# A change to a kernel

A Trainium2 kernel in raw Bass. Each change is traced through the code before it is run; then its result is given, and at the end why.

## The inputs

From the reference program:

~~~python
D_MODEL = 1024
BATCH = 1
SEQ = 256
DEPTH = 1
CHUNK = 64
MIX_WIDTH = D_MODEL
POOL_WIDTH = D_MODEL // 2
POOL_GROUPS = 4
POOL_GROUP_DIM = POOL_WIDTH // POOL_GROUPS
POOL_WINDOWS = (2, 4, 8, 16)
GDN_WIDTH = MIX_WIDTH - POOL_WIDTH
GDN_HEADS = 4
GDN_HEAD_DIM = GDN_WIDTH // GDN_HEADS
CONV_WIDTH = 4
D_FF = 4 * D_MODEL
EPS = 1e-6
IN_WIDTH = POOL_WIDTH + 4 * GDN_WIDTH + 2 * GDN_HEADS
DEPTH_2 = 2
N_MIXERS = 2
N_LAYERS_A = (DEPTH_2 + 1) // 2
N_LAYERS_B = DEPTH_2 // 2
SGU_BLOCK = 128
SGU_WIDTH = 2 * D_MODEL
SGU_GROUPS = 16
SGU_GROUP_DIM = SGU_WIDTH // SGU_GROUPS
RWKV_HEAD_DIM = 64
RWKV_HEADS = D_MODEL // RWKV_HEAD_DIM
DECAY_LORA = 64
AAA_LORA = 64
MV_LORA = 32
GATE_LORA = 128
FFN_HIDDEN = 4 * D_MODEL
RMS_EPS = 1e-6
LN_EPS = 1e-5
GN_EPS = 64e-5
_drawn_inputs = setup_inputs
def setup_inputs(seed=0):
    out = dict(first_inputs(seed))
    for name, value in second_inputs(seed + 1).items():
        if name != "x":
            out[name + "_2"] = value
    return out
def setup_inputs(seed=0):
    import zlib
    import numpy as np
    out = dict(_drawn_inputs(seed))
    spreads = {}
    factors = {'norm_mix': 2.822,
     'gdn_norm': 6.502,
     'norm_mlp': 3.088,
     'sgu_b_in_2': 4.931,
     'sgu_ln_g_2': 3.876,
     'sgu_ln_b_2': 8.0,
     'rwkv_w_lora_a_2': 8.0,
     'rwkv_w_lora_b_2': 8.0,
     'rwkv_a0_2': 5.141,
     'rwkv_ln_g_2': 5.074,
     'rwkv_ln_b_2': 8.0}
    for name, (base, spread) in spreads.items():
        noise = np.random.default_rng([zlib.crc32(name.encode()), seed]).standard_normal(out[name].shape)
        drawn = base * np.exp(spread * noise) if base else spread * noise
        out[name] = __import__('jax').numpy.asarray(drawn.astype(out[name].dtype))
    for name, factor in factors.items():
        out[name] = (out[name] * factor).astype(out[name].dtype)
    return out
~~~

## The kernel

This version passes the check below. Parts that the changes do not touch are left out, as marked.

~~~python
from contextlib import ExitStack
import concourse.bass as bass
import numpy as np
from concourse import mybir
F32 = mybir.dt.float32
F32R = mybir.dt.float32r
ALU = mybir.AluOpType
ACT = mybir.ActivationFunctionType
AX_X = mybir.AxisListType.X
P = 128
T = 256
D = 1024
# ... lines 13 to 22 left out
RH, RN = 16, 64
LN_EPS = 1e-5
GN_EPS = 64e-5
UNIT = 2048
RING = 4
# ... lines 28 to 33 left out
U_LORA = U_FFN2 + 4 * FCH
U_RKV = U_LORA
U_WO = U_RKV + 12
U_FFN3 = U_WO + 4
# ... lines 38 to 53 left out
for _name, _n in [
    ("ident", P), ("upper", P), ("upper_strict", P), ("neg_upper_strict", P), ("lower_strict", P),
# ... lines 56 to 60 left out
def constant_matrices():
    i = np.arange(P)[:, None]
    j = np.arange(P)[None, :]
    m = {
        "ident": i == j, "upper": i <= j, "upper_strict": i < j,
# ... lines 66 to 70 left out
        "heads": i // RN == j // RN,
# ... lines 72 to 80 left out
        self.engine, self.semaphore, self.n = engine, semaphore, 0
# ... lines 82 to 90 left out
def build_on(ctx, nc, dram, out, last_phase):
# ... lines 92 to 99 left out
    raw = [sb(f"raw{s}", [P, UNIT]) for s in range(RING)]
# ... lines 101 to 120 left out
    banks = ctx.enter_context(nc.psum_tensor("banks", [P, 4096], F32))
    bank = [banks[:, 512 * b:512 * b + 512] for b in range(8)]
    def carve(start, *shape):
        n = int(np.prod(shape))
        assert start + n <= ARENA, (start, n, ARENA)
        v = arena[:, start:start + n]
        if len(shape) == 2:
            v = v.rearrange("p (a b) -> p a b", b=shape[1])
        elif len(shape) == 3:
            v = v.rearrange("p (a b c) -> p a b c", b=shape[1], c=shape[2])
        return v
# ... lines 132 to 149 left out
    lo_done = sem("unit_low")
    w_used = sem("unit_used")
# ... lines 152 to 199 left out
    MX.ET, MX.R = carve(7256, 8, P), carve(7256, 8, P)
# ... lines 201 to 208 left out
    MX.Kd, MX.S = carve(14424, 4, P), carve(14936, 4, P)
# ... lines 210 to 278 left out
    RW = Buffers()
    RW.H = carve(0, KT, T + 1)
    RW.V = carve(0, KT, T)
    RW.XS = carve(2056, KT, T)
    RW.XK = carve(10248, KT, T)
    RW.w0, RW.lb = over_hid[:, 0:D], over_hid[:, D:2 * D]
    RW.g_lb = carve(5128, D)
    RW.IP = carve(6152, KT, CH, P)
    RW.HW = carve(6152, T)
    RW.K = carve(8200, KT, T)
    RW.sq = carve(0, KT, T)
    RW.prev = [carve(4104 + T * i, T) for i in range(2)]
    RW.A = carve(10248, KT, T)
    RW.LD = carve(12296, CH, D)
    RW.R = carve(12296, KT, T)
    RW.PC = carve(14344, KT, CH, P + 1)
    RW.HG = carve(16408, T)
    RW.a = over_hid[:, :].rearrange("p (a b) -> p a b", b=T)
    RW.la_raw = arena[:, 12288:14336]
    RW.la_sc = [carve(4104 + 4096 * i, KT, 2 * P) for i in range(2)]
    RW.omm, RW.omka, RW.kk1k = carve(16664, 48), carve(16712, 8), carve(16720, 8)
    RW.pz, RW.stats, RW.mv, RW.rs = (carve(16728, 8), carve(16736, 8, 6), carve(16784, 8, 2), carve(16800, 8, 1))
    second = lambda s, h: raw[s][:, 1024 * h:1024 * h + 1024].rearrange("p (a b) -> p a b", b=P)
# ... lines 302 to 310 stand in the diff
    MX.part = RW.Z[:].rearrange("p a b -> p (a b)")
# ... lines 312 to 322 stand in the diff
    C_DECAY = float(np.exp(-0.5))
    la_in, lora_in, g_lb_in = sem("lora_first_in"), sem("lora_in"), sem("gate_lora_in")
    la_scaled, la_hi_done, la_lo_done = sem("lora_scaled"), sem("lora_high"), sem("lora_low")
    la_mixed = sem("lora_by_token")
    h_ready, xs_part, xs_done, h_edge = (sem(n) for n in ("rwkv_input", "mix_part", "mixed", "rwkv_input_edge"))
    act_used = sem("activation_used")
    lora_ps, lora_h = sem("lora_in_psum"), sem("lora_hidden")
    yw_ps, yw_sum, ld_done = sem("decay_in_psum"), sem("decay_sum"), sem("decay_sigmoid")
    cum_ps, cum_done = sem("decay_cumulated_in_psum"), sem("decay_exp")
    ag_ps, ag_done = sem("gate_a_in_psum"), sem("gate_a")
    k_taken, r_taken, v_taken = sem("keys_taken"), sem("receptance_taken"), sem("values_taken")
    ks_done, kn_ps, kn_max, kn_done = (sem(n) for n in (
        "key_squares", "key_norms_in_psum", "key_norms_guarded", "key_norm_scales"))
    key_done, scaled = sem("keys_done"), sem("inverse_decayed")
    vt_ps, vt_done = sem("values_by_token_in_psum"), sem("values_by_token")
    bon, bon_ps, bon_done = sem("bonus_products"), sem("bonus_in_psum"), sem("bonus")
    rec_ps, rec_sb, rhs_ps = sem("recurrence_in_psum"), sem("recurrence_taken"), sem("first_sides_in_psum")
    pair_ps, diag_done = sem("l_in_psum"), sem("diagonals_taken")
    base_chain, base_done = sem("base_chain"), sem("base_inverted")
    l_masked, wide_w, wide_wt = sem("l_by_level"), sem("w_spread"), sem("wt_spread")
    w_corner = sem("w_corner_cleared")
    a_ready, rhs_done = sem("removal_keys"), sem("first_sides")
    tok_done, gn_done = sem("keys_by_token"), sem("group_norm_scales")
    tail_ps, tail_act, tail_sb = sem("tail_in_psum"), sem("tail_copied"), sem("tail_taken")
    yt_ps, out_done, z_taken = sem("outputs_by_channel"), sem("outputs"), sem("states")
    PE_TAIL = ["SA0", "TOK", "Z", "RHS1", "SA1", "Y"]
    ACT_TAIL = ["SA0", "TOK", "RHS1", "SA1"]
    SB_TAIL = ["STATS", "YN"]
    ps_at = lambda q, name: len(PE_TAIL) * q + PE_TAIL.index(name) + 1
    act_at = lambda q, name: len(ACT_TAIL) * q + ACT_TAIL.index(name) + 1
    sb_at = lambda q, name: len(SB_TAIL) * q + SB_TAIL.index(name) + 1
    rec_at = lambda q, name, m: 6 * q + 2 * ["AK", "RK", "RB"].index(name) + m + 1
    TAIL = lambda p: (bank[4], bank[5]) if p < 3 else (bank[6], bank[7])
# ... lines 356 to 358 left out
    def _(sp):
        def load(u, s, srcs, i=None, i_step=0):
            if i is None:
                if u >= RING:
                    sp.wait_ge(lo_done, u - RING + 1)
            else:
                sp.wait_ge(lo_done, i * i_step + (u - RING + 1))
            for dst, src in srcs:
                sp.dma_start(dst, src).then_inc(landed[s], 16)
        def inner(u, view, c):
            s = u % RING
            load(u, s, [(raw[s][:, :].rearrange("p (k n) -> p k n", k=KT), view[:, :, c * 256:c * 256 + 256])])
        def outer(u, view, k):
            s = u % RING
            load(u, s, [(two(raw[s][:, :]), view[:, k:k + 2, :])])
        def mlp(j, after_loop=lambda: None):
            up, down = ffn_v[j]
# ... lines 376 to 384 stand in the diff
                sp.wait_ge(tail_ps, ps_at(3, "Y"))
            def chunk(i):
                for q in range(4):
                    u = u0 + 2 + q
                    s = u % RING
                    if q < 2:
                        load(u, s, [(raw[s][:, :].rearrange("p (k n) -> p k n", k=KT),
                                     up[:, :, bass.ds(i * 512 + (512 + q * 256), 256)])], i, 4)
                    else:
                        load(u, s, [(two(raw[s][:, :]), down[:, bass.ds(i * 4 + (q - 2) * 2, 2), :])], i, 4)
            if j == 1 and on["rwkv"]:
                chunk(0)
                load_lora_first()
            with sp.Fori(1 if j == 1 and on["rwkv"] else 0, FCH - 1) as i:
# ... lines 399 to 402 left out
        def load_sgu():
            sp.wait_ge(x_done, X_MIX + 4)
            for dst, src in ((SG.ws[:], dram["w_s_t"]), (SG.bv[:], every(dram["sgu_b_in_2"][0:1, SGU_E:])),
                             (SG.T[:].rearrange("p a b -> p (a b)"), every(dram["sgu_b_s_2"].rearrange("a g i -> a (g i)")))):
                sp.dma_start(dst, src).then_inc(sgu_in, 16)
        def load_lora_first():
            sp.wait_ge(x_done, X_SGU + 4)
            v = RW.la_raw.rearrange("p (k n) -> p k n", k=KT)
            for dst, name in ((v[:, :, 0:64], "rwkv_w_lora_a_2"), (v[:, :, 64:P], "rwkv_a_lora_a_2"),
                              (v[:, :, P:2 * P], "rwkv_g_lora_a_2")):
                sp.dma_start(dst, by_k(dram[name][0])).then_inc(la_in, 16)
        for h in range(2):
            sp.dma_start(x[:, 4 * h:4 * h + 4, :],
                         dram["x_t"].rearrange("(k p) t -> p k t", p=P)[:, 4 * h:4 * h + 4, :]).then_inc(x_in[h], 16)
        for j, c in enumerate(IN_COLS):
            if j < 2:
                for t in range(2):
                    sp.dma_start(half_of(raw[j], t), w_in_v[:, :, c * 256 + t * P:c * 256 + t * P + P])\
# ... lines 421 to 423 left out
            if j == 2:
                sp.dma_start(cm[:], dram["constants"]).then_inc(cm_in, 16)
# ... lines 426 to 429 left out
        if on["sgu"]:
            for c in range(8):
                u, g, half = U_SGU + c, c // 2, c % 2
                load(u, u % RING, [(raw[u % RING][:, :].rearrange("p (k n) -> p k n", k=4),
# ... lines 434 to 440 left out
        if on["rwkv"]:
            for q in range(3):
                for c in range(4):
                    inner(U_RKV + 4 * q + c, rkv_v[(1, 0, 2)[q]], c)
                    if (q, c) == (0, 3):
                        sp.wait_ge(w_used, U_LORA)
                        for dst, src in ((RW.lb[0:64, :], dram["rwkv_w_lora_b_2"][0]),
                                         (RW.w0, every(dram["rwkv_w0_2"][0:1, :])),
                                         (RW.lb[64:P, :], dram["rwkv_a_lora_b_2"][0])):
                            sp.dma_start(dst, src).then_inc(lora_in, 16)
                    elif (q, c) == (1, 1):
                        sp.wait_ge(lora_ps, 1)
                        sp.dma_start(RW.g_lb[:], dram["rwkv_g_lora_b_2"][0]).then_inc(g_lb_in, 16)
            for c in range(4):
                inner(U_WO + c, wo_v, c)
# ... lines 456 to 459 left out
        for c in range(4):
            sp.wait_ge(x_done, n_out + c + 1)
            sp.dma_start(out.rearrange("(k p) t -> p k t", p=P)[:, 2 * c:2 * c + 2, :],
                         x[:, 2 * c:2 * c + 2, :]).then_inc(stored, 16)
        sp.wait_ge(stored, 64)
    @block.gpsimd
    def _(pool):
# ... lines 467 to 489 left out
        pool.tensor_tensor(MX.AT[:], MX.ET[:], over(cmat("upper"), 8), ALU.mult).then_inc(decay_mask, 1)
# ... lines 491 to 517 left out
        if on["rwkv"]:
# ... lines 519 to 529 left out
            pool.wait_ge(w_used, U_WO)
            pool.memset(RW.W6[0:32, :, 32:64], 0.0).then_inc(w_corner, 1)
    @block.scalar
    def _(act):
        chain = Chain(act, act_chain)
        def high(u, i=None):
# ... lines 536 to 538 left out
            if i is None:
                act.wait_ge(landed[s], landed_value(u))
                if u >= RING:
                    act.wait_ge(w_used, u - RING + 1)
            else:
                act.wait_ge(landed[s], i * 16 + landed_value(u))
                act.wait_ge(w_used, i * 4 + (u - RING + 1))
            nc.scalar.activation(whi[s][:], raw[s][:], ACT.Copy).then_inc(hi_done, 1)
# ... lines 547 to 561 left out
        def high_half(j, t):
            act.wait_ge(landed[j] if t else half_landed[j], 16)
            nc.scalar.activation(half_of(whi[j], t), half_of(raw[j], t), ACT.Copy).then_inc(hi_done if t else hi_half, 1)
# ... lines 565 to 683 left out
        for g in range(NPOOL):
            act.wait_ge(pool_ps, g // 2 + 1)
            if g == 0:
                act.wait_ge(w_used, 10)
# ... lines 688 to 692 left out
        for h in range(2):
            act.wait_ge(step_ps, 5 + h)
            nc.scalar.activation(MX.R[:].rearrange("p (a c) b -> p a (c b)", a=4)[:, 2 * h:2 * h + 2, :],
# ... lines 696 to 706 left out
        def mlp(j):
            u0, xd, h0 = FFN_U[j], FFN_X[j], FFN_H[j]
            for k in range(KT):
                act.wait_ge(x_done, xd + k // 2 + 1)
                if j == 0:
                    act.wait_ge(*((out_used, k + 1) if k < KT - 1 else (w_used, u0)))
                elif j == 1:
                    if k == 0:
                        act.wait_ge(w_used, U_SGO)
                elif k in (0, 6):
                    act.wait_ge(*((wo_done, 1) if k == 0 else (w_used, u0)))
# ... lines 718 to 723 left out
            def relu(i, s):
                act.wait_ge(w_used, i * 4 + (u0 - 2 + s + 1))
                act.wait_ge(h_lo, i * 2 + (h0 - 2 + s + 1))
                nc.scalar.activation(FB.r[:, 2 * s:2 * s + 2, :], two(bank[s][:]), ACT.Relu).then_inc(relu_done, 1)
            def square(i, s):
                act.wait_ge(relu_done, i * 2 + (16 * j + s + 1))
                if not (type(i) is int and i == 0):
                    act.wait_ge(w_used, i * 4 + (u0 + s + 1))
                nc.scalar.activation(hid_hi[:, 2 * s:2 * s + 2, :], FB.r[:, 2 * s:2 * s + 2, :], ACT.Square)\
                    .then_inc(h_hi, 1)
            for s in range(2):
                act.wait_ge(w_used, u0 + s + 1)
# ... lines 736 to 768 left out
        if on["sgu"]:
# ... lines 770 to 790 left out
            def gated_high(q):
                act.wait_ge(y_done, q + 1)
                if q >= 2:
                    act.wait_ge(w_used, U_SGO + q - 1)
# ... lines 795 to 816 left out
        if on["rwkv"]:
# ... lines 818 to 823 left out
            high(U_RKV + 2)
# ... lines 825 to 831 left out
            def mixed_high(q, k, xs):
# ... lines 833 to 835 left out
                elif q:
                    act.wait_ge(w_used, U_RKV + 4 * q)
                nc.scalar.activation(act_hi[:, k, :], xs[:, k, :], ACT.Copy).then_inc(a_hi, 1)
            def take_keys(c):
                act.wait_ge(w_used, U_RKV + c + 1)
                nc.scalar.activation(RW.K[:, 2 * c:2 * c + 2, :], two(bank[c % 2][:]), ACT.Copy).then_inc(k_taken, 1)
            def key_squares(c):
# ... lines 843 to 845 left out
                for t in range(2):
                    k = 2 * c + t
                    last = nc.scalar.activation(RW.a[:, k, :], RW.K[:, k, :], ACT.Square, scale=vcol("k_k", k))
# ... lines 849 to 857 left out
            def gate_a(c):
                act.wait_ge(ag_ps, c + 1)
                for t in range(2):
                    k = 2 * c + t
                    last = nc.scalar.activation(RW.A[:, k, :], two(bank[AG_BANKS[c]][:])[:, t, :], ACT.Sigmoid,
                                                bias=vcol("a0", k))
                last.then_inc(ag_done, 1)
            def decays(k):
                act.wait_ge(cum_ps, k + 2)
                b0 = CUM_BANKS[k]
                ps = banks[:, 512 * b0:512 * b0 + 1024].rearrange("p (k n) -> p k n", k=2)[:, :, 0:2 * (P + 1)]\
# ... lines 869 to 872 left out
            def take_values(c):
                act.wait_ge(w_used, U_RKV + 8 + c + 1)
# ... lines 875 to 879 left out
            def diagonals(q):
                act.wait_ge(pair_ps, 2 * q + 2)
                b0 = (4, 6)[q % 2]
                src = banks[:, 512 * b0:512 * b0 + 1024].rearrange("p (a b) -> p a b", a=8)
                for b in range(4):
                    rows = slice(32 * b, 32 * b + 32)
                    last = nc.scalar.activation(RW.DB[rows, :, 8 * q:8 * q + 8].rearrange("p i n -> p n i"),
# ... lines 887 to 891 left out
            high(U_RKV + 3)
# ... lines 893 to 901 left out
            high(U_RKV + 4)
# ... lines 903 to 918 left out
            high(U_RKV + 5)
# ... lines 920 to 926 left out
            high(U_RKV + 6)
            high(U_RKV + 7)
            key_scales(3)
            diagonals(0)
            high(U_RKV + 8)
            diagonals(1)
            diagonals(2)
            high(U_RKV + 9)
# ... lines 935 to 937 left out
            high(U_RKV + 10)
            high(U_RKV + 11)
            for c in range(4):
# ... lines 941 to 943 left out
                high(U_WO + c)
# ... lines 945 to 958 left out
                    last = nc.scalar.activation(dst[:, :, 32 * b:32 * b + 32],
                                                src[:, :, 8 * q:8 * q + 8].rearrange("p i n -> p n i"), ACT.Copy,
                                                scale=cm[:, CMATS["quads"][0] + b:CMATS["quads"][0] + b + 1])
                last.then_inc(done, 1)
            def spread_w(q):
                act.wait_ge(base_done, 1)
                if q:
                    act.wait_ge(inv_x_ps, XD + 2 * q)
                else:
                    act.wait_ge(w_used, U_WO)
                w = RW.WWB[:, :, 8 * q:8 * q + 8].rearrange("p i n -> p n i")
                nc.scalar.activation(RW.W5[:], w, ACT.Copy).then_inc(wide_w, 1)
                for b in range(2):
                    rows = slice(32 * b, 32 * b + 32)
# ... lines 973 to 980 stand in the diff
            def copied(p, name, dst, src):
                act.wait_ge(tail_ps, ps_at(p, name))
                nc.scalar.activation(dst, src, ACT.Copy).then_inc(tail_act, 1)
            four = lambda ap: ap.rearrange("p (a b) -> p a b", a=4)
            copy_sa0 = lambda p: copied(p, "SA0", RW.SA[:, 0:4, :], four(TAIL(p)[1][:, 0:T]))
            copy_tok = lambda p: copied(p, "TOK", RW.tok[:], four(TAIL(p)[0][:]))
            copy_rhs1 = lambda p: copied(p, "RHS1", RW.RHS[:, 4:8, :], four(TAIL(p)[0][:, 0:T]))
            copy_sa1 = lambda p: copied(p, "SA1", RW.SA[:, 4:8, :], four(TAIL(p)[0][:, T:2 * T]))
            def copy_rhs0(q):
                act.wait_ge(rhs_ps, q + 1)
                nc.scalar.activation(RW.RHS[:, 0:4, :], four(bank[6][:, 0:T]), ACT.Copy).then_inc(rhs_done, 1)
            def group_norm_scale(p):
                act.wait_ge(tail_sb, sb_at(p, "STATS"))
                rsqrt_of_sums(RW.rs, RW.mv[:, :, 1:2], 1.0, GN_EPS).then_inc(gn_done, 1)
            def output_high(ks):
                for k in ks:
# ... lines 997 to 1006 stand in the diff
                    copy_sa0(p)
                    copy_tok(p)
                if q < 3:
                    spread_w(q + 1)
                copy_rhs0(q)
                if q:
                    copy_rhs1(p)
                    copy_sa1(p)
                if q < 3:
                    spread_wt(q + 1)
                    if q:
                        group_norm_scale(p)
            output_high((0, 1))
            copy_sa0(3)
# ... lines 1021 to 1039 left out
    def _(dve):
        chain = Chain(dve, dve_chain)
        def low(u, i=None):
            s = u % RING
            dve.wait_ge(hi_done, u + 1 if i is None else i * 4 + (u + 1))
            nc.vector.tensor_tensor(wlo[s][:], raw[s][:], f32(whi[s][:]), ALU.subtract).then_inc(lo_done, 1)
# ... lines 1046 to 1059 left out
        def low_half(j, t):
            dve.wait_ge(hi_done if t else hi_half, j + 1)
            nc.vector.tensor_tensor(half_of(wlo[j], t), half_of(raw[j], t), half_of(f32(whi[j][:]), t), ALU.subtract)\
                .then_inc(lo_done if t else lo_half, 1)
# ... lines 1064 to 1070 left out
        def take_pre(i):
            j = CONV_UNITS[i]
            dve.wait_ge(w_used, U_IN + j + 1)
# ... lines 1074 to 1090 left out
        def take_pool(j):
            dve.wait_ge(w_used, U_IN + j + 1)
            nc.vector.tensor_tensor(MX.pu[:, 2 * (j - 4):2 * (j - 4) + 2, 16:T + 16], two(bank[j % 2][:]), rB2,
                                    ALU.mult).then_inc(proj_out, 1)
        def take_z(j):
            dve.wait_ge(w_used, U_IN + j + 1)
            nc.vector.tensor_tensor(MX.z[:, 2 * (j - 8):2 * (j - 8) + 2, :], two(bank[j % 2][:]), rB2, ALU.mult)\
                .then_inc(z_done, 1)
        def add_level(l):
            for h in range(2):
                hs = slice(4 * h, 4 * h + 4)
                dve.wait_ge(inv_d_ps, 2 * l + h + 1)
                if l:
                    dve.wait_ge(inv_wt, 2 * (l - 1) + h + 1)
                else:
                    dve.wait_ge(mx_wide, 1)
                nc.vector.tensor_tensor(MX.WT[:, hs, :], MX.WT[:, hs, :],
                                        bank[4 + h][:].rearrange("p (a b) -> p a b", a=4), ALU.add).then_inc(inv_wt, 1)
# ... lines 1109 to 1181 left out
        add_level(0)
# ... lines 1183 to 1197 left out
        add_level(1)
# ... lines 1199 to 1201 left out
        add_level(2)
# ... lines 1203 to 1226 left out
        for h in range(4):
            last = nc.vector.scalar_tensor_tensor(MX.R[:, h, :], bank[6][:, h * P:h * P + P], s[10][:, 0, h:h + 1],
# ... lines 1229 to 1267 left out
        for c in range(4):
            residual(c, OUT_BANKS[c], w_used, U_OUT)
# ... lines 1270 to 1364 left out
        def accumulated(a0, c, u_end):
            if c < 3:
                dve.wait_ge(acc_ps, a0 + c + 1)
            else:
                dve.wait_ge(w_used, u_end)
        if on["ffn1"]:
            mlp(0, lambda c: gating_low(c - 1) if c and on["sgu"] else None)
        if on["sgu"]:
# ... lines 1373 to 1404 left out
            for g in range(4):
# ... lines 1406 to 1411 left out
                dve.wait_ge(w_used, U_SGU + 2 * g + 2)
# ... lines 1413 to 1431 left out
            def gate(q):
                s = q % 2
                dve.wait_ge(sp_ps, q + 1)
                if q >= 2:
                    dve.wait_ge(h_hi, H_SGU + q - 1)
                for t in range(2):
                    g = 2 * q + t
                    chain.add(nc.vector.scalar_tensor_tensor(
                        two(SG.y[s][:, t, :]), two(two(bank[6 + s][:])[:, t, :]), vcol("sgu_ln_g", g),
                        over(SG.T[:, g, :], 2), ALU.mult, ALU.add))
                chain.settle()
                dve.wait_ge(u_act, 2 * q + 2)
                nc.vector.tensor_tensor(SG.y[s][:], SG.y[s][:], SG.U[:, 2 * q:2 * q + 2, :], ALU.mult).then_inc(y_done, 1)
                dve.wait_ge(h_hi, H_SGU + q + 1)
                dve.wait_ge(y_done, q + 1)
                nc.vector.tensor_tensor(hid_lo[:, 2 * s:2 * s + 2, :], SG.y[s][:], f32(hid_hi[:, 2 * s:2 * s + 2, :]),
                                        ALU.subtract).then_inc(h_lo, 1)
            for c in range(8):
                dve.wait_ge(w_used, U_SGU + 8 + c + 1)
# ... lines 1451 to 1466 left out
                if c in (5, 6):
                    gate(c - 5)
            low(U_SGU + 19)
            for q in range(1, 8):
                if q > 1:
                    gate(q)
# ... lines 1473 to 1484 left out
        if on["rwkv"]:
# ... lines 1486 to 1499 left out
            def take_receptance(c):
                dve.wait_ge(w_used, U_RKV + 4 + c + 1)
                dve.wait_ge(cum_done, 2 * c + 2)
                nc.vector.tensor_tensor(by_chunk(RW.R[:, 2 * c:2 * c + 2, :]), by_chunk(two(bank[c % 2][:])),
                                        RW.PC[:, 2 * c:2 * c + 2, :, 1:P + 1], ALU.mult).then_inc(r_taken, 1)
            def keys(c):
                cs = slice(2 * c, 2 * c + 2)
                av, kv, bv = (by_chunk(v[:, cs, :]) for v in (RW.a, RW.K, RW.A))
# ... lines 1508 to 1510 left out
                for t in range(2):
                    k = 2 * c + t
                    chain.add(nc.vector.scalar_tensor_tensor(RW.a[:, k, :], RW.K[:, k, :], RW.kk1k[:, k:k + 1],
# ... lines 1514 to 1516 left out
                for t in range(2):
                    k = 2 * c + t
                    chain.add(nc.vector.tensor_scalar(RW.KF[:, t, :], RW.A[:, k, :], vcol("k_a", k),
                                                      RW.omka[:, k:k + 1], ALU.mult, ALU.add))
                chain.settle()
                nc.vector.tensor_tensor(RW.K[:, cs, :], RW.K[:, cs, :], RW.KF, ALU.mult).then_inc(key_done, 1)
                chain.add(nc.vector.tensor_tensor(RW.A[:, cs, :], RW.A[:, cs, :], RW.a[:, cs, :], ALU.mult))
# ... lines 1524 to 1530 left out
            def bonus_products(q):
                dve.wait_ge(scaled, 2 * q + 2)
                if q:
                    dve.wait_ge(bon_ps, q)
                for t in range(2):
                    k = 2 * q + t
                    last = nc.vector.scalar_tensor_tensor(RW.BON[:, t, :], RW.R[:, k, :], vcol("r_k", k),
                                                          RW.K[:, k, :], ALU.mult, ALU.mult)
                last.then_inc(bon, 1)
            def bonus(q):
                dve.wait_ge(bon_ps, q + 1)
                dve.wait_ge(vt_ps, q + 1)
                v = RW.V[:, 2 * q:2 * q + 2, :]
                nc.vector.tensor_tensor(v, v, two(bank[7][:]), ALU.mult).then_inc(bon_done, 1)
# ... lines 1545 to 1552 left out
            low(U_RKV + 2)
# ... lines 1554 to 1561 left out
            low(U_RKV + 3)
# ... lines 1563 to 1567 left out
            low(U_RKV + 4)
# ... lines 1569 to 1572 left out
            low(U_RKV + 5)
# ... lines 1574 to 1579 left out
            low(U_RKV + 6)
            low(U_RKV + 7)
# ... lines 1582 to 1585 left out
            low(U_RKV + 8)
# ... lines 1587 to 1594 left out
            take_receptance(2)
            low(U_RKV + 9)
            dve.wait_ge(diag_done, 4)
            dve.wait_ge(key_done, 4)
            base.add(nc.vector.transpose(arena[:, 6152:7176], arena[:, 4104:5128]))
            base.settle()
            for j in range(NB - 1):
                if j in BASE_LOWS:
                    low(BASE_LOWS[j])
                if j == 6:
                    take_receptance(3)
                shape = [P, NB - 1 - j, j + 1]
                tmp = RW.part[:, 0:shape[1] * shape[2]].rearrange("p (a b) -> p a b", b=j + 1)
                base.add(nc.vector.tensor_tensor(tmp, RW.LB[:, j + 1:, j:j + 1].broadcast_to(shape),
                                                 RW.WB[:, j:j + 1, 0:j + 1].broadcast_to(shape), ALU.mult))
# ... lines 1610 to 1624 stand in the diff
                                            ALU.mult).then_inc(rec_sb, 1)
            def take_l(q):
                src = banks[:, 1024:2048].rearrange("p (a b) -> p a b", a=8)
                dve.wait_ge(pair_ps, 8 + 2 * q + 2)
                if q:
                    dve.wait_ge(inv_x_ps, XD + 2 * q)
# ... lines 1631 to 1636 stand in the diff
                dve.wait_ge(inv_d_ps, XD + 2 * q + l + 1)
                if l == 0:
                    for b in (0, 64):
                        ins = nc.vector.tensor_copy(WT[b:b + 32, :, b + 32:b + 64], eight(bank[1][b:b + 32, 0:T]))
                else:
                    ins = nc.vector.tensor_copy(WT[0:64, :, 64:P], eight(bank[1][0:64, :]))
                ins.then_inc(inv_wt, 1)
            def take_state(p):
                dve.wait_ge(tail_ps, ps_at(p, "Z"))
                for t in range(2):
                    last = nc.vector.scalar_tensor_tensor(RW.Z[:, t, :], TAIL(p)[1][:, T + t * P:T + t * P + P],
                                                          RW.pz[:, 2 * p + t:2 * p + t + 1], cmat("heads"), ALU.mult,
                                                          ALU.mult)
                last.then_inc(z_taken, 1)
            by_head = lambda p: TAIL(p)[1][:].rearrange("p (a b) -> p a b", a=8)
            def statistics(p):
                dve.wait_ge(tail_ps, ps_at(p, "Y"))
# ... lines 1654 to 1659 left out
            def normalise(p):
                dve.wait_ge(gn_done, p + 1)
                for n in range(8):
                    last = nc.vector.tensor_scalar(RW.YN[p % 2][:, n, :], by_head(p)[:, n, :], RW.mv[:, n, 0:1],
                                                   RW.rs[:, n, :], ALU.subtract, ALU.mult)
                last.then_inc(tail_sb, 1)
            def gate(p):
                dve.wait_ge(yt_ps, p + 1)
                cs = slice(2 * p, 2 * p + 2)
                for t in range(2):
                    k = 2 * p + t
                    chain.add(nc.vector.tensor_scalar(RW.R[:, k, :], two(TAIL(p)[1][:])[:, t, :], vcol("rwkv_ln_g", k),
                                                      vcol("rwkv_ln_b", k), ALU.mult, ALU.add))
                chain.settle()
                chain.add(nc.vector.tensor_tensor(RW.R[:, cs, :], RW.R[:, cs, :], RW.V[:, cs, :], ALU.add))
                chain.settle()
                nc.vector.tensor_tensor(RW.R[:, cs, :], RW.R[:, cs, :], two(TAIL(p)[0][:]), ALU.mult).then_inc(out_done, 1)
            def output_low(ks):
                for k in ks:
# ... lines 1679 to 1706 stand in the diff
            take_state(3)
            output_low((2, 3))
            statistics(2)
            normalise(2)
            gate(2)
            output_low((4, 5))
            statistics(3)
            normalise(3)
            gate(3)
            output_low((6, 7))
            residual(0, 0, w_used, U_WO)
            residual(1, 1, w_used, U_WO)
            if on["end"]:
                low(U_FFN3)
                mlp_low(2, 0)
            residual(2, 2, w_used, U_WO)
            if on["end"]:
                mlp_low(2, 1)
            residual(3, 3, w_used, U_WO)
# ... lines 1726 to 1738 left out
    def _(pe):
# ... lines 1740 to 1743 left out
        def project(u, b, a0=None):
            s = u % RING
            h, l = (w[s][:, :].rearrange("p (k n) -> p k n", k=KT) for w in (whi, wlo))
            pe.wait_ge(lo_done, u + 1)
# ... lines 1748 to 1754 left out
            last.then_inc(w_used, 1)
            return last
        def quarter(u, b, n):
            s = u % RING
            h, l = (w[s][:, :].rearrange("p (k n) -> p k n", k=KT) for w in (whi, wlo))
            if n == 0:
                pe.wait_ge(lo_done, u + 1)
# ... lines 1762 to 1766 left out
            if n == 3:
                ins.then_inc(w_used, 1)
        def project_by_tile(u, b, tile_used, a0=None):
            s = u % RING
            h, l = (w[s][:, :].rearrange("p (k n) -> p k n", k=KT) for w in (whi, wlo))
            pe.wait_ge(lo_done, u + 1)
            for k in range(KT):
# ... lines 1774 to 1778 left out
                ins.then_inc(tile_used if k < KT - 1 else w_used, 1)
# ... lines 1780 to 1793 left out
        def first(j, between=None):
            h, l = (w[j][:, :].rearrange("p (k n) -> p k n", k=KT) for w in (whi, wlo))
            for t in range(2):
                pe.wait_ge(lo_done if t else lo_half, j + 1)
# ... lines 1798 to 1805 left out
            ins.then_inc(w_used, 1)
# ... lines 1807 to 1845 left out
        for m in range(CH):
            for h in range(4):
                last = nc.tensor.matmul(bank[4 + m][:, h * P:h * P + P], MX.GS[:, 4 * m + h, :], cmat("upper"),
# ... lines 1849 to 1851 left out
        for h in range(4):
            nc.tensor.matmul(bank[7][:, h * P:h * P + P], MX.GO[:, h, :], cmat("upper"), start=True, stop=True)
        nc.tensor.matmul(bank[6][:, 20:24], cmat("upper"), MX.s[7][:, 1, :], start=True, stop=True)
# ... lines 1855 to 1950 left out
        for h in range(4):
            last = nc.tensor.matmul(bank[7][:, hp(h)], MX.WT[:, 4 + h, :], MX.R[:, h, :], start=True, stop=True)
# ... lines 1953 to 1968 left out
        def mixed_out(c, ks, done=None):
            s = (U_OUT + c) % RING
            h, l = (w[s][:, :].rearrange("p (k n) -> p k n", k=KT) for w in (whi, wlo))
            pe.wait_ge(lo_done, U_OUT + c + 1)
            for k in ks:
# ... lines 1974 to 1978 left out
                if k == KT - 1:
                    ins.then_inc(w_used, 1)
                elif c == 3:
                    ins.then_inc(out_used, 1)
        Rq = MX.R[:].rearrange("p (a c) b -> p a (c b)", a=4)
# ... lines 1984 to 1993 left out
        def accumulate(u, s, i=None, first=False, last=False):
            q = u % RING
            h, l = two(whi[q][:, :]), two(wlo[q][:, :])
            pe.wait_ge(lo_done, u + 1 if i is None else i * 4 + (u + 1))
# ... lines 1998 to 2006 left out
            ins.then_inc(w_used, 1)
        def mlp(j):
            u0, h0, a0 = FFN_U[j], FFN_H[j], FFN_A[j]
            def up(u, s, i=None, first=False):
                q = u % RING
                h, l = (w[q][:, :].rearrange("p (k n) -> p k n", k=KT) for w in (whi, wlo))
                pe.wait_ge(lo_done, u + 1 if i is None else i * 4 + (u + 1))
# ... lines 2014 to 2022 left out
                ins.then_inc(w_used, 1)
# ... lines 2024 to 2042 left out
        if on["sgu"]:
# ... lines 2044 to 2059 left out
            for c in range(8):
# ... lines 2061 to 2063 left out
                pe.wait_ge(lo_done, u + 1)
# ... lines 2065 to 2078 left out
                ins.then_inc(w_used, 1)
# ... lines 2080 to 2114 left out
        if on["rwkv"]:
# ... lines 2116 to 2131 left out
            def unit(n):
# ... lines 2133 to 2135 left out
                if n % 4 < 3 or n == 11:
                    project(U_RKV + n, n % 2, a0 if n % 4 == 0 else None)
                    return
                project_by_tile(U_RKV + n, n % 2, act_used)
# ... lines 2140 to 2180 left out
            def bonus_sums(q):
                pe.wait_ge(bon, q + 1)
                pe.wait_ge(rec_sb, rec_at(q, "RB", 1))
# ... lines 2184 to 2189 left out
            def pairs(q, left, right, banks, done):
                for m in range(CH):
                    for t in range(2):
                        for e in range(2):
                            es = slice(RN * e, RN * e + RN)
                            ms, o = slice(m * P, m * P + P), (2 * m + t) * P
                            ins = nc.tensor.matmul(bank[banks[e]][:, o:o + P], left[es, 2 * q + t, ms],
                                                   right[es, 2 * q + t, ms], start=True, stop=True)
                            if m == CH - 1 and t == 1:
                                ins.then_inc(done, 1)
            def diagonal_pairs(c):
# ... lines 2201 to 2208 left out
                pairs(c, RW.A, RW.a, (4, 5) if c % 2 == 0 else (6, 7), pair_ps)
# ... lines 2210 to 2242 left out
            def v_of(q, m, h, n=1):
                o = 256 * q + RN * h
                return RW.vtok[:, m, o:o + RN * n]
# ... lines 2246 to 2263 left out
            def right_products(q, l):
                WT = RW.WTs[q % 2]
# ... lines 2266 to 2277 left out
                        ins = nc.tensor.matmul(bank[1][0:64, 64 * g:64 * g + 64], RW.X6[64:P, g, :],
                                               WT[64:P, g, 64:P], start=True, stop=True)
                ins.then_inc(inv_d_ps, 1)
            def first_sides(q):
                pe.wait_ge(rec_sb, rec_at(q, "RB", 0))
                for h, (t, e) in enumerate(HEADS):
                    ins = nc.tensor.matmul(bank[6][:, h * RN:h * RN + RN], RW.AK[q % 2][:, mat(0, t, e), :],
                                           v_of(q, 0, h), start=True, stop=True)
                ins.then_inc(rhs_ps, 1)
            def first_solution(p):
                WT, (keys, sides) = RW.WTs[p % 2], TAIL(p)
                pe.wait_ge(inv_wt, WTD + 2 * p + 2)
                pe.wait_ge(rhs_done, p + 1)
                if p == 3:
# ... lines 2292 to 2297 stand in the diff
                ins.then_inc(tail_ps, 1)
                for i, src in enumerate((RW.A, RW.K)):
                    for t in range(2):
                        o = (2 * i + t) * P
                        ins = nc.tensor.transpose(keys[:, o:o + P], src[:, 2 * p + t, 0:P], ident)
                ins.then_inc(tail_ps, 1)
            def state(p):
                pe.wait_ge(tail_act, act_at(p, "TOK"))
                for t in range(2):
                    dst = TAIL(p)[1][:, T + t * P:T + t * P + P]
                    nc.tensor.matmul(dst, RW.tok[:, t, :], RW.SA[:, 2 * t:2 * t + 2, :].rearrange("p a b -> p (a b)"),
                                     start=True, stop=False)
                    ins = nc.tensor.matmul(dst, RW.tok[:, 2 + t, :], v_of(p, 0, 2 * t, 2), start=False, stop=True)
                ins.then_inc(tail_ps, 1)
            def second_sides(p):
                AK, dst = RW.AK[p % 2], TAIL(p)[0]
                pe.wait_ge(z_taken, p + 1)
                for t in range(2):
                    nc.tensor.matmul(dst[:, t * P:t * P + P], RW.a[:, 2 * p + t, P:T], RW.Z[:, t, :], start=True,
                                     stop=True)
                    for e in range(2):
                        h = 2 * t + e
                        ins = nc.tensor.matmul(dst[:, h * RN:h * RN + RN], AK[:, mat(1, t, e), :], v_of(p, 1, h),
                                               start=False, stop=True, skip_group_check=True)
                ins.then_inc(tail_ps, 1)
            def second_solution(p):
                WT = RW.WTs[p % 2]
                pe.wait_ge(tail_act, act_at(p, "RHS1"))
                for h, (t, e) in enumerate(HEADS):
                    ins = nc.tensor.matmul(TAIL(p)[0][:, T + h * RN:T + h * RN + RN], WT[:, mat(1, t, e), :],
                                           RW.RHS[:, 4 + h, :], start=True, stop=True)
                ins.then_inc(tail_ps, 1)
            def outputs(p):
                RK, RB, y = RW.RK[p % 2], RW.RB[p % 2], TAIL(p)[1]
                for h, (t, e) in enumerate(HEADS):
                    dst, n = y[:, h * RN:h * RN + RN], mat(0, t, e)
                    nc.tensor.matmul(dst, RK[:, n, :], v_of(p, 0, h), start=True, stop=False)
                    nc.tensor.matmul(dst, RB[:, n, :], RW.SA[:, h, :], start=False, stop=True)
                pe.wait_ge(tail_act, act_at(p, "SA1"))
                for t in range(2):
                    nc.tensor.matmul(y[:, T + t * P:T + t * P + P], RW.R[:, 2 * p + t, P:T], RW.Z[:, t, :],
                                     start=True, stop=True)
                    for e in range(2):
                        h, n = 2 * t + e, mat(1, t, e)
                        dst = y[:, T + h * RN:T + h * RN + RN]
                        nc.tensor.matmul(dst, RK[:, n, :], v_of(p, 1, h), start=False, stop=False,
                                         skip_group_check=True)
                        ins = nc.tensor.matmul(dst, RB[:, n, :], RW.SA[:, 4 + h, :], start=False, stop=True,
                                               skip_group_check=True)
                ins.then_inc(tail_ps, 1)
            def outputs_by_channel(p):
                gates, y = TAIL(p)
                pe.wait_ge(tail_act, act_at(p, "SA1"))
                for t in range(2):
                    k = 2 * p + t
                    nc.tensor.matmul(gates[:, t * T:t * T + T], RW.g_lb[:, k * P:k * P + P], RW.HG[:], start=True,
                                     stop=True)
                pe.wait_ge(tail_sb, sb_at(p, "YN"))
                for t in range(2):
                    for m in range(CH):
                        o = t * T + m * P
                        src = RW.YN[p % 2][:, 4 * m + 2 * t:4 * m + 2 * t + 2, :].rearrange("p a b -> p (a b)")
                        ins = nc.tensor.transpose(y[:, o:o + P], src, ident)
                ins.then_inc(yt_ps, 1)
            pe.wait_ge(vt_done, 2)
# ... lines 2363 to 2369 stand in the diff
                left_products(q, 0)
# ... lines 2371 to 2382 stand in the diff
                if q:
                    first_solution(p)
# ... lines 2385 to 2393 stand in the diff
                bonus_sums(q)
                if q:
                    second_solution(p)
                    outputs(p)
            def project_out(c, ks):
                s = (U_WO + c) % RING
                h, l = (w[s][:, :].rearrange("p (k n) -> p k n", k=KT) for w in (whi, wlo))
                pe.wait_ge(lo_done, U_WO + c + 1)
                for t in range(2):
                    for k in ks:
                        pe.wait_ge(a_lo, A_WO + k + 1)
                        cs = slice(t * P, t * P + P)
                        ins = split_matmul(bank[c][:, t * T:t * T + T], h[:, k, cs], l[:, k, cs], act_hi[:, k, :],
                                           act_lo[:, k, :], start=k == 0 and t == 0, stop=k == KT - 1,
# ... lines 2408 to 2413 left out
            second_sides(3)
# ... lines 2415 to 2425 left out
            for c in range(4):
                project_out(c, (6, 7)).then_inc(w_used, 1)
# ... lines 2428 to 2475 left out
~~~

## The check

Each version is built for the chip and then run in the instruction-level simulator with its race detector on. The run must end, and the outputs must be finite and agree with the reference within bounds. A version can fail by a data race, a semaphore race, a deadlock, NaN or inf, wrong values, a read of memory that it has not written, or a refusal by the build. The simulator fills memory that was never written with NaN and refuses most reads of bytes that still belong to an earlier tile.

## Change 1, to the kernel above

~~~diff
--- before.py
+++ after.py
@@ -302,9 +302,9 @@
     small = lambda o, n: over_act[:, o:o + 8 * n].rearrange("p (a b) -> p a b", b=n)
     RW.W5, RW.X5, RW.L5 = small(0, 32), small(256, 32), small(512, 32)
     RW.W6, RW.X6, RW.L6 = small(1024, 64), small(1536, 64), small(2048, 64)
-    RW.AK, RW.RK = [second(0, 0), carve(6152, 8, P)], [second(0, 1), carve(7176, 8, P)]
-    RW.RB, RW.WTs = [second(3, 0), carve(14344, 8, P)], [second(3, 1), second(1, 0)]
-    RW.YN = [a.rearrange("p a b -> p (a b)")[:, 0:512].rearrange("p (a b) -> p a b", b=RN) for a in RW.RB]
+    RW.AK, RW.RK = [carve(14344, 8, P), second(3, 1)], [carve(7176, 8, P), second(0, 0)]
+    RW.RB, RW.WTs = [second(3, 0), second(0, 1)], [small(2560, P), second(2, 1)]
+    RW.YN = [raw[3][:, 0:512].rearrange("p (a b) -> p a b", b=RN), small(3584, RN)]
     RW.RHS, RW.SA = carve(15368, 8, RN), carve(15880, 8, RN)
     RW.BON = raw[2][:, 0:512].rearrange("p (a b) -> p a b", b=T)
     RW.tok, RW.Z = MX.qg, sb("state", [P, 2, P])
@@ -312,11 +312,11 @@
     NB, NM = 32, 32
     blocks = lambda v: v.rearrange("p (a b) -> p a b", b=NB)
     RW.DB, RW.LB, RW.WB = blocks(arena[:, 4104:5128]), blocks(arena[:, 6152:7176]), blocks(arena[:, 7176:8200])
-    RW.WTB, RW.WWB = RW.DB, blocks(raw[2][:, 1024:2048])
+    RW.WTB, RW.WWB = RW.DB, RW.LB
     RW.rB = RW.Z[:].rearrange("p a b -> p (a b)")
     RW.KF, RW.part = RW.tok[:].rearrange("p a b -> p (a b)").rearrange("p (a b) -> p a b", b=T), RW.Z[:].rearrange("p a b -> p (a b)")
     RW.vtok = RW.XS.rearrange("p a b -> p (a b)").rearrange("p (m n) -> p m n", m=CH)
-    BASE_LOWS = {8: U_RKV + 10, 15: U_RKV + 11, 24: U_WO}
+    BASE_LOWS = {8: U_RKV + 10, 15: U_RKV + 11}
     MIXES = [3, 4, 5, 1, 0, 2]
     CUM_BANKS = [4, 5, 2, 3, 4, 5, 2, 3]
     AG_BANKS = [6, 7, 2, 3]
@@ -376,9 +376,9 @@
             u0 = FFN_U[j]
             if j == 2:
                 sp.wait_ge(bon_ps, 4)
+                sp.wait_ge(tail_ps, ps_at(3, "SA1"))
             inner(u0, up, 0)
             if j == 2:
-                sp.wait_ge(tail_ps, ps_at(2, "Y"))
                 sp.wait_ge(out_done, 3)
             inner(u0 + 1, up, 1)
             if j == 2:
@@ -973,8 +973,8 @@
                     nc.scalar.activation(RW.W6[rows, :, rows], w[rows, :, :], ACT.Copy).then_inc(wide_w, 1)
             def spread_wt(q):
                 act.wait_ge(base_done, 2)
-                if q < 2:
-                    act.wait_ge(lo_done, U_WO + 2 * q + 2)
+                if q == 1:
+                    act.wait_ge(lo_done, U_WO + 1)
                 if q > 1:
                     act.wait_ge(tail_ps, ps_at(q - 2, "SA1"))
                 spread(RW.WTs[q % 2], RW.WTB, q, wide_wt)
@@ -997,10 +997,11 @@
                     act.wait_ge(out_done, k // 2 + 1)
                     nc.scalar.activation(act_hi[:, k, :], RW.R[:, k, :], ACT.Copy).then_inc(a_hi, 1)
             spread_w(0)
-            spread_wt(0)
             for q in range(4):
                 p = q - 1
                 take_x(q, 0)
+                if q == 0:
+                    spread_wt(0)
                 take_w(q)
                 take_x(q, 1)
                 if q:
@@ -1610,15 +1611,11 @@
                 base.settle()
                 base.add(nc.vector.tensor_tensor(RW.WB[:, j + 1:, 0:j + 1], RW.WB[:, j + 1:, 0:j + 1], tmp, ALU.add))
                 base.settle()
-            dve.wait_ge(lo_done, U_WO + 1)
             nc.vector.transpose(RW.WWB, RW.WB.rearrange("p i c -> p c i")).then_inc(base_done, 1)
-            nc.vector.transpose(RW.WTB, RW.WB).then_inc(base_done, 1)
-            low(U_WO + 1)
-            dve.wait_ge(lo_done, U_WO + 2)
             four = lambda ap: ap.rearrange("p (a b) -> p a b", a=4)
             eight = lambda ap: ap.rearrange("p (a b) -> p a b", a=8)
             def masked(q, name, dst, mask):
-                b0 = 2 if name == "RK" else 6
+                b0 = 6 if name != "RK" else 2 if q else 4
                 for m in range(CH):
                     dve.wait_ge(rec_ps, rec_at(q, name, m))
                     nc.vector.tensor_tensor(dst[:, 4 * m:4 * m + 4, :], four(bank[b0 + m][:]), over(cmat(mask), 4),
@@ -1631,6 +1628,8 @@
                 for b in (0, 64):
                     ins = nc.vector.tensor_copy(RW.L5[b:b + 32, :, :], src[b:b + 32, :, b + 32:b + 64])
                 ins.then_inc(l_masked, 1)
+                if q == 0:
+                    nc.vector.transpose(RW.WTB, RW.WB).then_inc(base_done, 1)
                 nc.vector.tensor_copy(RW.L6[0:64, :, :], src[0:64, :, 64:P]).then_inc(l_masked, 1)
             def add_level(q, l):
                 WT = RW.WTs[q % 2]
@@ -1679,28 +1678,40 @@
                     dve.wait_ge(a_hi, A_WO + k + 1)
                     nc.vector.tensor_tensor(act_lo[:, k, :], RW.R[:, k, :], f32(act_hi[:, k, :]), ALU.subtract)\
                         .then_inc(a_lo, 1)
+            dve.wait_ge(w_used, U_WO)
             take_l(0)
+            dve.wait_ge(base_done, 2)
             for q in range(4):
                 p = q - 1
+                masked(q, "AK", RW.AK[q % 2], "upper_strict")
                 if q == 0:
+                    masked(q, "RK", RW.RK[q % 2], "upper")
+                    low(U_WO)
+                    add_level(q, 0)
+                    low(U_WO + 1)
+                    add_level(q, 1)
+                    take_l(q + 1)
+                    dve.wait_ge(lo_done, U_WO + 2)
+                    masked(q, "RB", RW.RB[q % 2], "upper")
+                    bonus_products(q)
                     low(U_WO + 2)
-                    low(U_WO + 3)
-                    dve.wait_ge(lo_done, U_WO + 4)
-                masked(q, "AK", RW.AK[q % 2], "upper_strict")
-                add_level(q, 0)
-                masked(q, "RK", RW.RK[q % 2], "upper")
-                if q > 1:
-                    gate(q - 2)
-                masked(q, "RB", RW.RB[q % 2], "upper")
-                bonus_products(q)
-                add_level(q, 1)
-                if q:
+                    bonus(q)
+                    dve.wait_ge(lo_done, U_WO + 3)
+                else:
+                    add_level(q, 0)
+                    masked(q, "RK", RW.RK[q % 2], "upper")
+                    if q > 1:
+                        gate(q - 2)
+                    masked(q, "RB", RW.RB[q % 2], "upper")
+                    bonus_products(q)
+                    add_level(q, 1)
                     take_state(p)
-                if q < 3:
-                    take_l(q + 1)
-                bonus(q)
-                if q < 3:
-                    if q:
+                    if q < 3:
+                        take_l(q + 1)
+                    bonus(q)
+                    if q == 1:
+                        low(U_WO + 3)
+                    if q < 3:
                         statistics(p)
                         normalise(p)
             output_low((0, 1))
@@ -2292,6 +2303,8 @@
                     pe.wait_ge(bon_done, 4)
                 elif p:
                     pe.wait_ge(out_done, p)
+                else:
+                    pe.wait_ge(rec_sb, rec_at(0, "RK", 1))
                 for h, (t, e) in enumerate(HEADS):
                     ins = nc.tensor.matmul(sides[:, h * RN:h * RN + RN], WT[:, mat(0, t, e), :], RW.RHS[:, h, :],
                                            start=True, stop=True)
@@ -2363,7 +2376,9 @@
             pairs(0, RW.A, RW.a, (2, 3), pair_ps)
             values_by_token(3)
             pe.wait_ge(diag_done, 4)
+            pairs(0, RW.K, RW.a, (6, 7), rec_ps)
             pe.wait_ge(vt_done, 4)
+            pairs(0, RW.K, RW.R, (4, 5), rec_ps)
             pe.wait_ge(g_lb_in, 16)
             for q in range(4):
                 p = q - 1
@@ -2371,12 +2386,15 @@
                 if q:
                     pe.wait_ge(rhs_done, q)
                     pe.wait_ge(bon_done, q)
-                pairs(q, RW.K, RW.a, (6, 7), rec_ps)
+                    pairs(q, RW.K, RW.a, (6, 7), rec_ps)
                 if q > 1:
                     outputs_by_channel(q - 2)
                 right_products(q, 0)
                 pe.wait_ge(l_masked, 2 * q + 2)
-                pairs(q, RW.K, RW.R, (2, 3), rec_ps)
+                if q:
+                    pairs(q, RW.K, RW.R, (2, 3), rec_ps)
+                else:
+                    pairs(1, RW.A, RW.a, (2, 3), pair_ps)
                 left_products(q, 1)
                 pe.wait_ge(rec_sb, rec_at(q, "AK", 1))
                 pairs(q, RW.A, RW.R, (6, 7), rec_ps)
@@ -2385,9 +2403,12 @@
                 right_products(q, 1)
                 if q:
                     state(p)
-                if q < 3:
+                if 0 < q < 3:
                     pe.wait_ge(rec_sb, rec_at(q, "RK", 1))
                     pairs(q + 1, RW.A, RW.a, (2, 3), pair_ps)
+                first_sides(q)
+                if q:
+                    second_sides(p)
                 first_sides(q)
                 if q:
                     second_sides(p)
~~~

### Trace

1. The hunks in order.
- Buffers: `RW.AK`, `RW.RK`, `RW.RB`, `RW.WTs`, `RW.YN` move between `raw` halves, the arena and `over_act`.
- `RW.WWB` becomes `RW.LB`. `BASE_LOWS` loses `24: U_WO`.
- Sync queue: the j == 2 load waits on `tail_ps` at `ps_at(3, "SA1")` before `inner(u0, up, 0)`, and the `ps_at(2, "Y")` wait goes.
- Scalar: `spread_wt` waits `lo_done >= U_WO + 1` only for q == 1. `spread_wt(0)` moves after `take_x(0, 0)`.
- Vector: the `lo_done` waits and `low(U_WO + 1)` after the base inverse go, and the `RW.WTB` transpose moves into `take_l(0)`. `masked` reads RK of q = 0 from banks 4 and 5.
- Vector loop: q = 0 gets its own order, with three `low` calls spread inside it; `low(U_WO + 3)` goes to trip q = 1.
- Tensor: `first_solution(0)` waits on `rec_sb` for RK of q = 0. The AK and RK pairs of q = 0 go ahead of the loop, and the L pairs of q = 1 go where RK of q = 0 stood.
- Tensor, last hunk: `if 0 < q < 3`, and three lines added: `first_sides(q)`, `if q:`, `second_sides(p)`.

2. Do the new views fit? `small(o, n)` takes `8 * n` columns of `over_act`. `small(2560, P)` is 2560 to 3584 and `small(3584, RN)` is 3584 to 4096. `RW.L6`, `small(2048, 64)`, ends at 2560, so none overlap. The width of `over_act` is in a left-out line. `carve(14344, 8, P)` ends at 15368, where `RW.RHS` begins. These are ranges without collision among themselves.

3. Does `RW.WWB = RW.LB` overwrite live data? `RW.LB` is read in the base loop by the `tmp` products, and the transpose into `RW.WWB` follows the last `base.settle()`. The reads are then done. The old transpose into `RW.WTB` keeps its source `RW.WB` at arena 7176 to 8200, and `RW.RK[0]` is that same range. `masked(0, "RK", ...)` writes it after `dve.wait_ge(base_done, 2)`, which waits for the moved transpose. That closes the question.

4. Do the q = 0 counts on `rec_ps` and `rec_sb` hold? `pairs` increments once per e at m == CH - 1, or in the printed shape per m with `t == 1` matching; `rec_at` allots two per name. PE issues AK, then RK, before the loop, and RB inside it. Vector calls `masked` AK, RK, RB in that order. The order matches `["AK", "RK", "RB"]`, and the counts 1 to 6 are unchanged.

5. Do banks 4 and 5 conflict at q = 0? `TAIL(0)` is banks 4 and 5. The first writer there is `first_solution(0)`, in trip q = 1. The added line `pe.wait_ge(rec_sb, rec_at(0, "RK", 1))` makes it follow Vector's reads of RK. The earlier diagonal reads of those banks are behind `pe.wait_ge(diag_done, 4)`. No conflict.

6. Does PE overwrite banks 2 and 3 at q = 0 before `take_l(0)` has read them? `pe.wait_ge(l_masked, 2 * q + 2)` stands directly before the new `pairs(1, RW.A, RW.a, (2, 3), pair_ps)`, and 2 is reached after the L6 copy. `take_l(1)` then waits `pair_ps >= 8 + 2 + 2`. Consistent. For q = 1 and 2 the `0 < q < 3` block waits for RK and writes pairs of q + 1, giving 2 and 3; every q is covered once.

7. The last hunk on PE. After it the loop body reads `first_sides(q)`, `if q: second_sides(p)`, `first_sides(q)`, `if q: second_sides(p)`, then `bonus_sums(q)`. The hunk header counts 9 old lines and 12 new ones, and the old version has a single pair of calls followed by `bonus_sums(q)`. So each call is issued twice. Is the repeat harmless?

8. Trip q = 0. The first `first_sides(0)` waits `rec_sb >= rec_at(0, "RB", 0)` = 5, writes `bank[6][:, 0:256]` and increments `rhs_ps` to 1. `second_sides` is skipped. The second `first_sides(0)` waits on the same value, already met, writes the same columns of bank 6 again and increments `rhs_ps` to 2. Nothing between the two waits on Scalar.

9. The reader is `copy_rhs0(0)`: `act.wait_ge(rhs_ps, q + 1)`, that is 1, then an activation from `bank[6][:, 0:T]` into `RW.RHS[:, 0:4, :]`. The value 1 arrives with the first call's last matmul. Scalar may then read bank 6 while the four repeated matmuls write it. PE's only wait there is `rec_sb`, which comes from Vector, so no edge runs from the copy to the second writes; the edge that would, `pe.wait_ge(rhs_done, q)`, comes in the next trip. Equal data does not help: the Trainium skill's PSUM page says that a TensorE write and a ScalarE access to one bank and quadrant at once raise a collision, and that readers mostly get wrong data.

10. Trip q = 1. `rhs_ps` is 2 on entry, so `copy_rhs0(1)`, which waits for 2, no longer waits for `first_sides(1)` at all. It may read bank 6 while `pairs(1, ...)` is still using it. Here the values of RHS can also be wrong. For q = 3 the wait 4 was met at the end of trip 1.

11. The tail counts drift as well. At q = 1, `tail_ps` gets SA0 = 1, TOK = 2, Z = 3, the first `second_sides(0)` = 4, the second = 5, `second_solution` = 6, `outputs` = 7. `copy_sa1(0)` waits `ps_at(0, "SA1")` = 5, met by the repeated sides before `second_solution(0)` has written `TAIL(0)[0][:, T:2 * T]`. `copy_rhs1(0)` waits for 4 and reads `TAIL(0)[0][:, 0:T]` while the repeat rewrites it. `statistics(0)` waits for 6, which SA1 now gives, so it may run beside `outputs(0)`.

12. Could this be a hang or a semaphore race instead? Each added increment only raises a count, so no wait is left unmet. All increments of `rhs_ps` and of `tail_ps` come from PE, whose matmuls complete in program order, so the value is well defined; the accesses behind it are not ordered.

13. Weighing. The moved buffers and the new q = 0 order showed no printed fault; the deciding lines of `take_x` and `left_products` are left out. The duplicated calls give unordered accesses on every schedule, first at q = 0 between the repeated `first_sides(0)` matmuls and `copy_rhs0(0)` on bank 6. Wrong values would follow later, behind it. The forecast is a data race in PSUM.

Verdict before the run: it fails with a data race (chance of passing: 3 in 100).

### Result

The version failed with a data race.

~~~text
PsumBankConflict: PSUM bank conflict (core 0): Activation READ(banks) and the earlier PE WRITE(banks) both use PSUM bank 6, partitions 0-31, and nothing orders them: the earlier instruction is PE instruction #5799 and engine Activation is only synchronized with PE instructions through #5795.
Prior Instruction I-7983 :  PE Matmult out=[dt.float32@banks_set+3264:[[4096, 128], [1, 64]]] in=[dt.float32@sb_arena_set+2248:[[16896, 128], [1, 64]], dt.float32@sb_arena_set+14984:[[16896, 128], [1, 128]]] start_tensor_calc=True stop_tensor_calc=True tile_size=(128, 128) tile_position=(0, 0)  update:S[first_sides_in_psum]++1
Current Instruction I-1565 : ACT Activation wait:S[first_sides_in_psum]>=1 out=[dt.float32@sb_arena_set+15368:[[16896, 128], [1, 256]]] in=[dt.float32@banks_set+3072:[[4096, 128], [1, 256]], 0, 1, 0] func=ActivationFunctionType.Copy  update:S[first_sides]++1
~~~

## Trying a fix

Steps 7 to 9 found this: Activation instruction I-1565 waits `first_sides_in_psum` >= 1 and reads bank 6, while the earlier PE #5799 is a repeated `first_sides(0)` matmul; the wait covers PE only through #5795. The repeat must go, with the second `second_sides(p)`.

~~~diff
--- before.py
+++ after.py
@@ -2410,7 +2410,4 @@
                 if q:
                     second_sides(p)
-                first_sides(q)
-                if q:
-                    second_sides(p)
                 bonus_sums(q)
                 if q:
~~~

Each trip again adds one to `rhs_ps`, and each tail adds six to `tail_ps`, so `rhs_ps >= q + 1` covers the matmuls that `copy_rhs0` reads and `ps_at` counts match again. The moved buffers and the new q = 0 order stay. The risk is a second fault there, hidden so far: likely in the left-out `take_x`, `left_products` or `over_act` lines. The printed waits before the reused `raw` halves look sufficient, so a pass is expected. Chance of passing: 88 in 100.

The patched version passed the check.

The pass confirms the deletion: each call stands once per trip. It cures the fault, adds no wait and gives up nothing of the moved buffers or the new q = 0 order. Those hunks were not run singly, so none is proven alone, and the patched version was not run on a chip. Removing only the repeated `first_sides(q)` would leave the extra `tail_ps` increments of `second_sides(p)`.

## Why change 1 failed

The deciding rule is that a count releases only the accesses ordered before it: a consumer that it frees needs an edge back before PE writes the same quadrant of that PSUM bank again. The Trainium skill's PSUM page says that a TensorE write and a ScalarE read on one bank and quadrant at once raise `PSUM_COLLISION`, whether or not they touch the same bytes. A chip would be exposed whenever they overlap (not run).

Before the change, bank 6 had one `first_sides(q)` per trip, and its next writer after trips 0 to 2, `pairs(q, RW.K, RW.a, (6, 7), rec_ps)` of the next trip, stood behind `pe.wait_ge(rhs_done, q)`.

The trace in hindsight. Steps 7 to 9 decided it.

Step 4 is false where it says "per m with `t == 1` matching": the test is `if m == CH - 1 and t == 1`, so both increments come at the last m, one for each e. Its total of two per call stands.

The second faults in steps 10 and 11 follow from the same lines and are gone in the patched version; that they would show was not run. Step 10 is false, though, where it lets `copy_rhs0(1)` read bank 6 while `pairs(1, ...)` is still using it. Scalar runs `copy_tok(0)` first, and its wait for 2 on `tail_ps` is met only by `first_solution(0)`, which the tensor queue issues after every `pairs(1, ...)` call. What stands is that the copy may read bank 6 before `first_sides(1)` has written it. For the moved buffers and the new q = 0 order of steps 2 to 6, the check found no fault in the patched version.

To carry over. When a change leaves a call repeated, recount every semaphore that call increments against its consumers' thresholds, and check whether the repeat rewrites memory that the first count already released.
